# A change to a kernel

A Trainium2 kernel in Tile. Each change is traced through the code before it is run; then its result is given, and at the end why.

## The inputs

From the reference program:

~~~python
D_MODEL = 1024
BATCH = 1
SEQ = 512
DEPTH = 1
CHUNK = 128
A_GROUPS = 8
A_WIDTH = 1024
A_GROUP_DIM = A_WIDTH // A_GROUPS
N_HEADS = 8
N_KV_HEADS = 2
HEAD_DIM = 128
IDX_HEADS = 8
IDX_DIM = 64
TOPK_MAX = 256
Q_BLOCK = 128
ROPE_THETA = 500000.0
ROT_DIM = HEAD_DIM // 4
IDX_ROT_DIM = IDX_DIM // 4
D_FF = -(-8 * D_MODEL // (3 * 256)) * 256
EPS = 1e-6
NEG_INF = -1e30
IN_SIZES = (A_WIDTH, A_WIDTH, N_HEADS * HEAD_DIM, N_KV_HEADS * HEAD_DIM,
            N_KV_HEADS * HEAD_DIM, IDX_HEADS * IDX_DIM, IDX_DIM, IDX_HEADS,
            D_MODEL, D_MODEL)
IN_COLS = sum(IN_SIZES)
kernel_name = "hybrid_gated_gmlp_dsa_block"
_drawn_inputs = setup_inputs
def setup_inputs(seed: int = 0) -> dict:
    key = jax.random.key(seed)
    ks = jax.random.split(key, 24)
    f32 = jnp.float32
    nrm = lambda k_, shape, scale: jax.random.normal(k_, shape, f32) * scale
    d = D_MODEL
    x = jax.random.normal(ks[0], (BATCH, SEQ, d), f32)
    c = jax.random.normal(ks[1], (BATCH, d), f32)
    offset = jax.random.randint(ks[2], (BATCH, 1), 0, 1024, dtype=jnp.int32)
    positions = offset + jnp.arange(SEQ, dtype=jnp.int32)[None, :]
    return {
        "x": x,
        "c": c,
        "positions": positions,
        "w_ada": nrm(ks[3], (DEPTH, d, 6 * d), 0.5 * d ** -0.5),
        "b_ada": nrm(ks[4], (DEPTH, 6 * d), 0.02),
        "norm1_g": 1.0 + nrm(ks[5], (DEPTH, d), 0.02),
        "w_in": nrm(ks[6], (DEPTH, d, IN_COLS), d ** -0.5),
        "gmlp_ln_g": 1.0 + nrm(ks[7], (DEPTH, A_WIDTH), 0.02),
        "gmlp_ln_b": nrm(ks[8], (DEPTH, A_WIDTH), 0.02),
        "gmlp_w_s": nrm(ks[9], (DEPTH, A_GROUPS, CHUNK, CHUNK), 0.5 * CHUNK ** -0.5),
        "gmlp_b_s": 1.0 + nrm(ks[10], (DEPTH, A_GROUPS, CHUNK), 0.02),
        "idx_k_ln_g": 1.0 + nrm(ks[11], (DEPTH, IDX_DIM), 0.02),
        "idx_k_ln_b": nrm(ks[12], (DEPTH, IDX_DIM), 0.02),
        "w_proj_a": nrm(ks[13], (DEPTH, A_WIDTH, d), A_WIDTH ** -0.5),
        "w_proj_b": nrm(ks[14], (DEPTH, N_HEADS * HEAD_DIM, d), (N_HEADS * HEAD_DIM) ** -0.5),
        "w_out": nrm(ks[15], (DEPTH, d, d), d ** -0.5),
        "norm2_g": 1.0 + nrm(ks[16], (DEPTH, d), 0.02),
        "w_ffn_in": nrm(ks[17], (DEPTH, d, 2 * D_FF), d ** -0.5),
        "w_ffn_out": nrm(ks[18], (DEPTH, D_FF, d), D_FF ** -0.5),
        "final_norm_g": 1.0 + nrm(ks[19], (d,), 0.02),
    }
def setup_inputs(seed=0):
    import zlib
    import numpy as np
    out = dict(_drawn_inputs(seed))
    spreads = {}
    factors = {'b_ada': 2.858,
     'norm1_g': 8.0,
     'gmlp_ln_g': 8.0,
     'gmlp_ln_b': 8.0,
     'gmlp_b_s': 8.0,
     'idx_k_ln_g': 8.0,
     'idx_k_ln_b': 8.0,
     'norm2_g': 8.0,
     'final_norm_g': 2.837}
    for name, (base, spread) in spreads.items():
        noise = np.random.default_rng([zlib.crc32(name.encode()), seed]).standard_normal(out[name].shape)
        drawn = base * np.exp(spread * noise) if base else spread * noise
        out[name] = __import__('jax').numpy.asarray(drawn.astype(out[name].dtype))
    for name, factor in factors.items():
        out[name] = (out[name] * factor).astype(out[name].dtype)
    return out
~~~

## The kernel

This version passes the check below. Parts that the changes do not touch are left out, as marked.

~~~python
import math
from collections import deque
from contextlib import ExitStack
import concourse.bass as bass
import concourse.tile as tile
from concourse import mybir
from concourse._compat import with_exitstack
F32 = mybir.dt.float32
F32R = mybir.dt.float32r
I32 = mybir.dt.int32
AF = mybir.ActivationFunctionType
OP = mybir.AluOpType
AX = mybir.AxisListType
S = 512
D = 1024
# ... lines 16 to 23 left out
def block_kernel(ctx: ExitStack, tc: tile.TileContext, x, positions, w_ada, b_ada, w_in,
# ... lines 25 to 27 left out
    T, V, A, P, SY = nc.tensor, nc.vector, nc.scalar, nc.gpsimd, nc.sync
    ctx.enter_context(tc.manual_schedule())
    base = ctx.enter_context(tc.tile_pool(name="base", bufs=1))
    psum = ctx.enter_context(tc.tile_pool(name="psum", bufs=1, space=bass.MemoryType.PSUM))
    x, out = x[0], out[0]
    w_ada, w_in, w_ffn_in, w_ffn_out = w_ada[0], w_in[0], w_ffn_in[0], w_ffn_out[0]
    w_pa, w_pb, w_o = w_proj_a[0], w_proj_b[0], w_out[0]
    def bank(k, name="bank"):
        return psum.tile([128, 512], F32, name=name, tag=f"b{k}", bufs=1)
    def f(ap):
        return ap.bitcast(F32)
    def rows_bcast(vec, n):
        return bass.AP(tensor=vec.tensor, offset=vec.offset, ap=[[0, 128], [1, n]])
    def mm3(o, wl, rl, start, stop, **kw):
        (wh, wlo), (rh, rlo) = wl, rl
        T.matmul(o, wh, rh, start=start, stop=False, **kw)
        T.matmul(o, wh, rlo, start=False, stop=False, **kw)
        T.matmul(o, wlo, rh, start=False, stop=stop, **kw)
    stream, wseq, chunk = [], [], {}
    st = dict(prep=0, limit=1 << 30)
    RAWB = 3
    mrot = [0]
    def add_w(src, kts, c0, n, lo=None, where=None):
        stream.append(dict(kind="w", src=src, kts=kts, c0=c0, n=n, lo=lo or V, where=where))
        wseq.append(len(stream) - 1)
        return len(stream) - 1
    def add_m(dma, fn, early=False, mid=True):
        stream.append(dict(kind="m", fn=fn, dma=dma, early=early, mid=mid and not early))
        return len(stream) - 1
    def issue(i):
        e = stream[i]
        if e["kind"] == "m" and e["early"]:
            k = mrot[0]
            mrot[0] += 1
            raw = s2pair(k % 8, F32).rearrange("p a n -> p (a n)")
        elif e["kind"] == "m" and e["mid"]:
            raw = mid.tile([128, 1024], F32, name="mraw", tag="A2", bufs=1)
        else:
            raw = base.tile([128, 1024], F32, name="raw", tag="raw", bufs=RAWB)
        e["raw"] = raw
        if e["kind"] == "m":
            e["dma"](raw)
            return
        k0, nk, n = e["kts"][0], len(e["kts"]), e["n"]
        src = e["src"][k0 * 128:(k0 + nk) * 128, :]
        e["view"] = lambda t: t[:, :nk * n].rearrange("p (j n) -> p j n", j=nk)
        v = e["view"](raw)
        o = 0
        for c0, cn in (e["c0"] if isinstance(e["c0"], tuple) else ((e["c0"], n),)):
            SY.dma_start(v[:, :, o:o + cn], src[:, c0:c0 + cn].rearrange("(j p) n -> p j n", p=128))
            o += cn
    def prep(i):
        e = stream[i]
        if e["kind"] == "m":
            e["fn"](e["raw"])
            return
        m = len(e["kts"]) * e["n"]
        if e["where"] is None:
            hi = base.tile([128, 1024], F32R, name="hi", tag="hi", bufs=3)
            lo = base.tile([128, 1024], F32R, name="lo", tag="lo", bufs=3)
        else:
            t = ffn[0].tile([128, 2, 1024], F32R, name="wx", tag=e["where"], bufs=1)
            hi, lo = t[:, 0], t[:, 1]
        if i == W1[0]:
            V.tensor_copy(hi[:, :m], e["raw"][:, :m])
        else:
            A.activation(hi[:, :m], e["raw"][:, :m], AF.Copy)
        if e["lo"] == "later":
            e["do"] = lambda: V.tensor_sub(lo[:, :m], e["raw"][:, :m], f(hi[:, :m]))
        else:
            e["lo"].tensor_sub(lo[:, :m], e["raw"][:, :m], f(hi[:, :m]))
        chunk[i] = (e["view"](hi), e["view"](lo))
    def ensure(upto):
        upto = min(upto, len(stream) - 1, st["limit"] - 1)
        while True:
            for i in range(st["prep"], min(st["prep"] + 16, len(stream), st["limit"])):
                if "raw" in stream[i]:
                    continue
                if room(i):
                    issue(i)
                elif stream[i]["kind"] == "w" or not stream[i]["mid"]:
                    break
            if st["prep"] > upto:
                break
            prep(st["prep"])
            st["prep"] += 1
    def room(i):
        e = stream[i]
        pend = stream[st["prep"]:i]
# ... lines 117 to 120 left out
        return sum(p["kind"] == "w" or not (p["early"] or p["mid"]) for p in pend) < RAWB
    def get(i, ahead=2):
        k = wseq.index(i)
        ensure(wseq[min(k + ahead, len(wseq) - 1)])
        return chunk[i]
    cols = base.tile([128, 59], F32, name="cols")
# ... lines 127 to 132 left out
    cst = base.tile([128, 256], F32, name="cst")
    ident, triu = cst[:, 0:128], cst[:, 128:256]
    mid_stack = ExitStack()
    mid = mid_stack.enter_context(tc.tile_pool(name="mid", bufs=1))
    ffn = []
    def s2pair(k, dt=F32R, name="s2"):
        return base.tile([128, 2, S], dt, name=f"{name}{k}", tag=f"S2_{k}", bufs=1)
    wa = w_ada.rearrange("(p j) n -> p j n", j=8)
    accw = mid.tile([128, 2, 2, 256], F32, name="accw", tag="P0", bufs=1)
    UNITS = tuple((k, 1) for k in range(8))
    def mac(o, w, j, first, on_act=False):
        if first and on_act:
            A.activation(o, w, AF.Copy, scale=cs[:, j:j + 1])
        elif first:
# ... lines 147 to 149 left out
    def mod_w(u):
# ... lines 151 to 153 left out
        for j0 in range(0, 8, nj):
            def dma(raw, j0=j0):
                v = raw.rearrange("p (j s n) -> p j s n", j=nj, s=2)
                m = 2 if u == 0 and j0 else nj
                for j in range(0, nj, m):
                    for s in range(2):
                        SY.dma_start(v[:, j:j + m, s, :],
                                     wa[:, j0 + j:j0 + j + m, s * D + k0 * 128:s * D + k0 * 128 + n])
            def fn(raw, j0=j0):
                v = raw.rearrange("p (j s n) -> p j s n", j=nj, s=2)
                for j in range(nj):
                    mac(accw[:, u % 2, :, :n], v[:, j], j0 + j, j0 + j == 0, u > 1)
            yield dma, fn
    acc = {}
    def mod_sec(sec):
        for half in range(2):
            for q in range(4):
                def dma(raw, half=half, q=q):
                    v = raw.rearrange("p (j n) -> p j n", j=2)
                    SY.dma_start(v, wa[:, 2 * q:2 * q + 2, sec * D + half * 512:sec * D + (half + 1) * 512])
                def fn(raw, half=half, q=q):
                    if q == 0:
                        acc[sec, half] = base.tile([128, 512], F32, name="acc", tag="acc", bufs=2)
                    v = raw.rearrange("p (j n) -> p j n", j=2)
                    for j in range(2):
                        mac(acc[sec, half], v[:, j], 2 * q + j, q == 0 and j == 0)
                    if q == 3:
                        ah = None
                        if sec == 5:
                            return
                        if sec == 2:
                            ah = t512("ah", F32R)
                            al = base.tile([128, 512], F32R, name="al", tag="acc", bufs=2)
                            V.tensor_copy(ah, acc[sec, half])
                            V.tensor_sub(al, acc[sec, half], f(ah))
                            acc[sec, half] = al
                        sec_done.append((sec, half, tick[0] + 2, ah))
                yield dma, fn
    def group(src, c0, n=256, K=8, mods=None, pool=False, where=None, nm=1, mraw=True):
        ids = []
        for k0 in range(0, K, 4):
            ids.append(add_w(src, list(range(k0, min(K, k0 + 4))), c0, n,
                             P if pool == 2 or pool and k0 % 8 == 0 else V, where.pop(0) if where else None))
            for _ in range(nm):
# ... lines 198 to 203 left out
    for c in "00w11w22w33w44w55w66w77w":
        if c == "w":
            W1.append(add_w(w_in, [len(W1)], ((3072, 256), (3584, 512)), 768, "later"))
        else:
            W1M.append(add_m(*next(mods1[int(c)]), True))
    W_Q = [group(w_in, 2048 + 256 * g) for g in range(2)]
    W_VKI = [add_w(w_in, kts, ((3328, 256), (4096, 72)), 328) for kts in ([0, 1, 2], [3, 4, 5], [6, 7])]
    W_Q += [group(w_in, 2048 + 256 * g) for g in range(2, 4)]
    def mods_mid():
        for sec in (2, 3, 4):
            yield from mod_sec(sec)
# ... lines 215 to 217 left out
    W_GA, W_PA = [], []
    for g in range(4):
        W_GA.append(group(w_in, 4168 + 256 * g, mods=mm_, pool=2))
        W_PA.append(group(w_pa, 256 * g, mods=mm_ if g < 3 else None, pool=2))
    W_GB = [group(w_in, 5192 + 256 * g, pool=2 * (g == 1), mods=mm_ if g > 1 else None, mraw=False) for g in range(4)]
    stream[W_GB[1][0]]["lo"] = V
    W_PB = [group(w_pb, 256 * g, pool=True, mods=mm_ if g < 3 else None, mraw=False) for g in range(4)]
    W_O = []
    for n_, (h, k0) in enumerate(((0, 0), (1, 0), (0, 2), (1, 2), (0, 4), (0, 6), (1, 4), (1, 6))):
        W_O.append((h, add_w(w_o, [k0, k0 + 1], 512 * h, 512, V, (None, None, None, "E2", "E0", "E1", "E3", "E4")[n_])))
    mg = mod_sec(5)
    W_F = []
    for g in range(2):
        wh = ["E5", "E6", "E0", "E1"] if g == 0 else None
        W_F.append([group(w_ffn_in, 256 * g, where=wh)])
# ... lines 233 to 239 stand in the diff
    xt = []
    for i in range(4):
        t = base.tile([128, D], F32, name=f"x{i}", tag=f"X{i}", bufs=1)
        SY.dma_start(t, x[i * 128:(i + 1) * 128, :])
        xt.append(t)
        if i == 0:
            SY.dma_start(cst[:, 0:128], consts[:, 0:128])
            issue(W1M[0])
    issue(W1M[1])
    A.activation(cs, cs, AF.Silu)
    posi = mid.tile([128, 128], I32, name="posi", tag="A0", bufs=1)
    P.dma_start(posi, positions)
    sm = base.tile([128, 64], F32, name="sm")
    mhalf = base.tile([128, 8], F32, name="mhalf")
    ones = mid.tile([128, 128], F32, name="ones", tag="A3", bufs=1)
    onesr = base.tile([128, 128], F32R, name="onesr")
    P.memset(mhalf, -0.5)
    P.memset(ones, 1.0)
    V.tensor_copy(onesr, ones)
    def t512(name, dt=F32):
        return base.tile([128, 512], dt, name=name, tag="t512", bufs=3)
    def rstd(dst, src, n, scale):
        P.tensor_scalar(dst, src, scale, EPS, op0=OP.mult, op1=OP.add)
        P.tensor_tensor(dst, dst, mhalf[:, :n], op=OP.pow)
    def split(hi, lo, src):
        A.activation(hi, src, AF.Copy)
        V.tensor_sub(lo, src, f(hi))
# ... lines 267 to 269 left out
    ch = chain.append
# ... lines 271 to 286 left out
    tab = {"i": mid.tile([128, 2, S], F32, name="tab_i", tag="G2", bufs=1),
           "q": mid.tile([128, 2, S], F32, name="tab_q", tag="G3", bufs=1)}
    P.memset(tab["i"][:, 0], 1.0)
    P.memset(tab["i"][:, 1], 0.0)
# ... lines 291 to 294 left out
    def table_dma(b):
        o = slice(b * 128, (b + 1) * 128)
        for h in range(2):
            P.dma_start(tab["q"][h * 16:(h + 1) * 16, :, o], sn[b * 32:b * 32 + 16, 2 * h:2 * h + 2, :])
            for q in range(2):
                P.dma_start(tab["i"][q * 64 + h * 8:q * 64 + h * 8 + 8, :, o],
                            sn[b * 32:b * 32 + 16:2, 2 * h:2 * h + 2, :])
    def run_chain(n):
        for _ in range(n):
            if chain:
                chain.pop(0)()
    junk = mid.tile([128, D], F32, name="junk", tag="P1", bufs=1)
    ss1 = sm[:, 0:4]
    for b_ in (bsc1, bsc2):
        V.tensor_scalar(b_, b_, 1.0, None, op0=OP.add)
    V.tensor_mul(bsc1, bsc1, n1c)
    Gc = base.tile([128, 2, 16], F32, name="Gc")
    gate_b = {1: base.tile([128, D], F32, name="gate1b", tag="gate", bufs=1)}
    def sec_tasks(flush=False):
        tick[0] += 1
        while sec_done:
            sec, half, t, ah = sec_done[0]
            if t >= tick[0] and not flush:
                break
            sec_done.pop(0)
            a = acc[sec, half]
            p = bank(mbank[0], "mod")
            if sec in (2, 5):
                T.matmul(p, onesr, ah, start=True, stop=False)
                T.matmul(p, onesr, a, start=False, stop=True)
                d = gate_b[1 if sec == 2 else 2][:, half * 512:(half + 1) * 512]
                V.tensor_add(d, d, p)
                continue
            for k in range(4):
                T.transpose(p[:, k * 128:(k + 1) * 128], a[:, k * 128:(k + 1) * 128], ident)
            o = slice(half * 4, half * 4 + 4)
            if sec == 3:
                d = Gc[:, 1, 8 + half * 4:12 + half * 4]
                V.tensor_reduce(d, p.rearrange("p (k n) -> p k n", k=4), op=OP.add, axis=AX.X)
                V.tensor_add(d, d, bsh2[:, o])
            else:
                d = Gc[:, 1, half * 4:half * 4 + 4]
                V.tensor_reduce(d, p.rearrange("p (k n) -> p k n", k=4), op=OP.add, axis=AX.X)
                V.tensor_add(d, d, bsc2[:, o])
                V.tensor_mul(d, d, n2c[:, o])
    mbank = [7]
    hT = [(base.tile([128, S], F32R, name=f"h{kt}", tag=f"S1_{kt}", bufs=1),
           base.tile([128, S], F32R, name=f"hl{kt}", tag=f"S1_{8 + kt}", bufs=1)) for kt in range(8)]
    hfs = {}
    G1 = base.tile([128, 2, 8], F32, name="G1")
    def unit_of(kt):
        return next((u for u, (k0, _) in enumerate(UNITS) if k0 == kt), None)
    def stage_M(kt):
# ... lines 348 to 351 left out
        pm = bank(7, "modS")
# ... lines 353 to 357 left out
    def stage_T(kt):
        pt = bank(6, "xT")
# ... lines 360 to 362 left out
    def stage_G(kt, pm):
        if pm is None:
            return
        o = slice(kt, kt + 1)
        A.activation(G1[:, 0, o], pm[:, 0:1], AF.Identity, bias=bsh1[:, o])
        A.activation(G1[:, 1, o], pm[:, 1:2], AF.Identity, scale=n1c[:, o], bias=bsc1[:, o])
    def stage_E(kt, pt):
        g, sh = G1[:, 1, kt:kt + 1], G1[:, 0, kt:kt + 1]
        A.activation(hT[kt][0], pt, AF.Identity, scale=g, bias=sh)
        hf = hfs[kt] = t512("hf")
        A.activation(hf, pt, AF.Identity, scale=g, bias=sh)
    warm = bank(0, "warm")
    def keep_warm(n):
        for _ in range(n):
            T.matmul(warm[:, :128], ident, ident, start=True, stop=True)
    keep_warm(33)
    def norm1(i):
        A.activation(junk, xt[i], AF.Square, accum_out=ss1[:, i:i + 1])
        rstd(ss1[:, i:i + 1], ss1[:, i:i + 1], 1, 1.0 / D)
    def scale_x(i, c0, c1):
        V.tensor_scalar(xt[i][:, c0:c1], xt[i][:, c0:c1], ss1[:, i:i + 1], None, op0=OP.mult)
    def act_scale(i, c):
        A.activation(xt[i][:, c], xt[i][:, c], AF.Copy, scale=ss1[:, i:i + 1])
    norm1(0)
    run_chain(9)
    act_scale(0, slice(0, D))
    ensure(W1M[0])
# ... lines 390 to 392 left out
    scale_x(1, 0, D)
    norm1(3)
    act_scale(2, slice(0, D))
    act_scale(3, slice(0, 256))
    ensure(W1[0])
    stage_G(0, stage_M(0))
    stream[W1[0]]["do"]()
# ... lines 400 to 402 left out
    act_scale(3, slice(256, D))
    pk = [bank(4, "k0"), bank(5, "k1")]
    pqi = [bank(i, f"qi{i}") for i in range(4)]
# ... lines 406 to 409 left out
    for kt in range(8):
        hi, lo = chunk[W1[kt]]
# ... lines 412 to 415 left out
        wl = [(hi[:, 0, m * 128:(m + 1) * 128], lo[:, 0, m * 128:(m + 1) * 128]) for m in range(6)]
        hh, hl = hT[kt]
        kw = dict(skip_group_check=True)
# ... lines 419 to 486 left out
        for tk in range(4):
            A.activation(kit[:, tk], pv[tk][:, 256:320], AF.Copy)
        for tk in range(4):
# ... lines 490 to 492 left out
        for tk in range(4):
# ... lines 494 to 496 left out
        for tk in range(4):
# ... lines 498 to 500 left out
        for tk in range(4):
# ... lines 502 to 508 left out
        for tk in range(4):
            T.transpose(kp[0][:, tk * 128:(tk + 1) * 128], kin[:, tk], ident)
    def ki_a():
        p = kp[0]
        kr.append(mid.tile([128, S], F32, name="kr", tag="A1", bufs=1))
        A.activation(kr[0], p, AF.Identity, scale=igc, bias=ibc)
# ... lines 515 to 545 left out
        P.affine_select(d, d, pattern=[[-1, 128]], compare_op=OP.is_ge, fill=fill, base=0, channel_multiplier=1)
# ... lines 547 to 565 left out
    def opt_b(ids, K, rhs, banks, evac, per_chunk=None, post=None, midway=None):
        pb = [bank(b, "pb") for b in banks]
        for i in ids:
            if per_chunk:
                per_chunk()
            hi, lo = get(i)
            kts = stream[i]["kts"]
# ... lines 573 to 586 left out
    def opt_a_mm(o, tk, hi, lo, kts, lhs, K, first=True):
        for j, kt in enumerate(kts):
            a = tuple(t[:, tk * 128:(tk + 1) * 128] for t in lhs[kt])
            mm3(o, a, (hi[:, j], lo[:, j]), kt == 0 and first, kt == K - 1, skip_group_check=True)
# ... lines 591 to 630 left out
    def vki():
        pv.extend(bank(b, f"pv{i}") for i, b in enumerate((4, 5, 2, 3)))
        for ci, i in enumerate(W_VKI):
            q_tasks()
            hi, lo = get(i)
            kts = stream[i]["kts"]
# ... lines 637 to 676 left out
    for _ in range(16):
# ... lines 678 to 680 left out
        bg.append((0.5, lambda i=i: topk_end(i)))
# ... lines 682 to 684 left out
    for g in range(4):
        pb = [bank2(b, "pav") for b in nbanks()]
        for i in W_AV[g]:
# ... lines 688 to 697 left out
            hi, lo = get(i)
# ... lines 699 to 764 left out
    AS = {}
# ... lines 766 to 835 left out
    def at_T(u):
        i, hp = aun[u]
        pt, _ = AS["p", u]
        th = mid.tile([128, 4, 2, 128], F32R, name="th", tag="A2", bufs=1)
# ... lines 840 to 853 left out
    def at_pv(u):
        i, hp = aun[u]
        th, tl = AS["t", u]
        g = hp // 2
        p = bank(6, "pv")
        for s in range(i + 1):
            mm3(p[:, :256], (v_hi[:, s, g * 128:(g + 1) * 128], v_lo[:, s, g * 128:(g + 1) * 128]),
                (th[:, s].rearrange("p e n -> p (e n)"), tl[:, s].rearrange("p e n -> p (e n)")),
                s == 0, s == i)
        o = slice(i * 128, (i + 1) * 128)
# ... lines 864 to 867 left out
    def gb_part(n, ahead=2):
        for k in range(gbn[0], min(gbn[0] + n, 32)):
            g, kt = divmod(k, 8)
            i = W_GB[g][kt // 4]
            hi, lo = get(i, ahead)
            if k % 2 == 0:
                mbank[0] = (7, 1, 0, 7)[g]
                sec_tasks()
            if kt == 0:
                gbp[g] = [bank(b, "pgb") for b in ((0, 1), (7, 0), (1, 7), (0, 1))[g]]
            for m in range(2):
                cc = slice(m * 128, (m + 1) * 128)
                mm3(gbp[g][m], (hi[:, kt % 4, cc], lo[:, kt % 4, cc]), hT[kt], kt == 0, kt == 7)
            if kt == 7:
                for m in range(2):
                    A.activation(gbt[g][:, m], gbp[g][m], AF.Copy)
# ... lines 884 to 887 left out
    for s in range(NU + 3):
        if s >= 3:
            yh, yl, pp = at_pv(s - 3)
            A.activation(yh, pp, AF.Copy)
# ... lines 892 to 898 left out
        if 2 <= s <= NU + 1:
            for o, ol, p in at_T(s - 2):
                A.activation(o, p, AF.Copy)
# ... lines 902 to 909 left out
    mbank[0] = 6
    for g in range(4):
        A.activation(gbt[g], gbt[g], AF.Sigmoid)
    for i in range(4):
        xt[i] = base.tile([128, D], F32, name=f"xr{i}", tag=f"X{i}", bufs=1)
        P.dma_start(xt[i], x[i * 128:(i + 1) * 128, :])
    mT = []
    for m in range(8):
        mT.append((base.tile([128, S], F32R, name=f"mh{m}", tag=f"S1_{m}", bufs=1),
                   base.tile([128, S], F32R, name=f"ml{m}", tag=f"S1_{8 + m}", bufs=1)))
    def pb_evac(g):
        def ev(pb):
            ts = {}
            for m in range(2):
                k = 2 * g + m
                t = ts[m] = t512("mg")
                V.tensor_mul(t, pb[m], gbt[g][:, m])
                V.tensor_add(t, t, part[k // 4][:, k % 4])
                A.activation(mT[k][0], t, AF.Copy)
            for m in range(2):
                k = 2 * g + m
                V.tensor_sub(mT[k][1], ts[m], f(mT[k][0]))
# ... lines 932 to 934 left out
    sec_tasks(True)
    mid_stack.close()
    ffn.append(ctx.enter_context(tc.tile_pool(name="ffn", bufs=1)))
    ss2 = base.tile([128, 4, 5], F32, name="ss2")
# ... lines 939 to 941 left out
    def resid(p, c0, n, slot, tk, gate):
        cs_ = slice(c0, c0 + n)
        t = t512("rt")
# ... lines 945 to 947 left out
    def row_rstd(tk):
        V.tensor_reduce(r2[:, tk:tk + 1], ss2[:, tk], op=OP.add, axis=AX.X)
        P.tensor_tensor(r2[:, tk:tk + 1], r2[:, tk:tk + 1], mhalf[:, :1], op=OP.pow)
    HB = {}
    for kh in range(2):
        for th in range(2):
            HB[kh, th] = [base.tile([128, 4, 256], F32R, name="h2", tag=f"S2_{(kh * 2 + th) * 2 + e}", bufs=1)
# ... lines 955 to 957 left out
    def norm2_x(half):
        t = ffn[0].tile([128, 2, D], F32, name="xn", tag="E7", bufs=1)
        for tk in (2 * half, 2 * half + 1):
            xn[tk] = t[:, tk % 2]
            if tk % 2:
                A.activation(xn[tk], xt[tk], AF.Copy, scale=r2[:, tk:tk + 1])
            else:
                V.tensor_scalar(xn[tk], xt[tk], r2[:, tk:tk + 1], None, op0=OP.mult)
    def norm2_T(half, kts):
        if half == 0:
            for kh in range(2):
                t = ffn[0].tile([128, 4, 256], F32, name="h2f", tag=f"F{kh}", bufs=1)
                for j in range(4):
                    h2f[kh * 4 + j, 0] = t[:, j]
                h2f["t", kh, 0] = [t[:, 0:2], t[:, 2:4]]
        else:
            for kh in range(2):
                h2f["t", kh, 1] = []
                for q in range(2):
                    t = base.tile([128, 2, 256], F32, name="h2f", tag=f"S1_{kh * 2 + q}", bufs=1)
                    h2f["t", kh, 1].append(t)
                    for j in range(2):
                        h2f[kh * 4 + q * 2 + j, 1] = t[:, j]
        for k2 in kts:
            p = bank(4 + k2, "x2T")
# ... lines 983 to 987 left out
            for k in range(2):
                kt = k2 * 2 + k
                g, s = Gc[:, 1, kt:kt + 1], Gc[:, 1, 8 + kt:9 + kt]
                src = p[:, k * 256:(k + 1) * 256]
                hi, lo = (t[:, kt % 4] for t in HB[kt // 4, half])
                A.activation(hi, src, AF.Identity, scale=g, bias=s)
                hf = h2f[kt, half]
                if kt % 4 == 3:
                    A.activation(hf, src, AF.Identity, scale=g, bias=s)
                else:
                    V.tensor_scalar(hf, src, g, s, op0=OP.mult, op1=OP.add)
                V.tensor_sub(lo, hf, f(hi))
    wch = {}
    WF0 = W_F[0][0] + W_F[0][1]
    OORD = (W_O, [W_O[n_] for n_ in (0, 2, 4, 5, 1, 3, 6, 7)])
    for half in range(2):
        po = {}
        for n_, (h, i) in enumerate(OORD[half]):
            if half == 0:
                wch[i] = get(i, min(4, 7 - n_))
            hi, lo = wch[i]
            kts = stream[i]["kts"]
            if kts[0] == 0:
                po[h] = [bank(4 - 4 * half + 2 * h + e, "po") for e in range(2)]
            for e in range(2):
                opt_a_mm(po[h][e], 2 * half + e, hi, lo, kts, mT, 8)
            if kts[0] == 6:
                for e in range(2):
                    resid(po[h][e], 512 * h, 512, h, 2 * half + e, gate_b[1])
            if half == 1:
                if n_ == 1:
                    for e in range(2):
                        row_rstd(e)
                    norm2_x(0)
                if n_ == 2:
                    norm2_T(0, range(4))
                if n_ in (3, 4, 5):
                    ensure(WF0[n_ - 3])
    for e in range(2, 4):
        row_rstd(e)
    norm2_x(1)
# ... lines 1029 to 1035 stand in the diff
                gq[m] = base.tile([128, S], F32, name="gq", tag=f"S1_{m + 8 if m < 8 else m - 8}", bufs=1)
            else:
                n = 4 if m < 20 else 2
# ... lines 1039 to 1044 stand in the diff
        def ev(pb):
            for m in range(2):
                fs[m] = t512("fs")
                A.activation(fs[m], pb[m], AF.Silu)
        return ev
    def fu_evac(g):
        def ev(pb):
            for m in range(2):
                V.tensor_mul(gtile(2 * g + m), fs[m], pb[m])
        return ev
    EV = (f_evac, fu_evac)
    TB = {}
    def t_diff():
        for q in range(2):
            b11, b21, b12, b22 = (h2f["t", kh, th][q] for th in range(2) for kh in range(2))
# ... lines 1060 to 1063 left out
    def t_split(n):
        kh, th = ((0, 0), (1, 1), (0, 1), (1, 0))[n - 1]
        t = ffn[0].tile([128, 2, 4, 256], F32R, name="tb", tag=("E2", "E4", "E3", "E7")[n - 1], bufs=1)
        for q in range(2):
            split(t[:, 0, 2 * q:2 * q + 2], t[:, 1, 2 * q:2 * q + 2], h2f["t", kh, th][q])
        TB[n] = (t[:, 0], t[:, 1])
    NQ = 18
    sraw, sw = {}, {}
    def s_issue(q):
        if q >= NQ:
# ... lines 1074 to 1076 left out
        for kh in range(2):
            if q % 2 and kh:
                t = ffn[0].tile([128, 4, 2, 128], F32, name="raw", tag="F0", bufs=1)
            else:
                t = base.tile([128, 4, 2, 128], F32, name="raw", tag="raw", bufs=RAWB)
            SY.dma_start(t.rearrange("p j a n -> p j (a n)"),
                         w_ffn_in[kh * 512:(kh + 1) * 512, c0:c0 + 256].rearrange("(j p) n -> p j n", p=128))
            sraw[q].append(t)
    def s_pair(q, n):
        if q % 2 == 0:
            return (base.tile([128, 4, 2, 128], F32R, name="hi", tag="hi", bufs=3),
                    base.tile([128, 4, 2, 128], F32R, name="lo", tag="lo", bufs=3))
        if n < 2:
            t = ffn[0].tile([128, 2, 4, 2, 128], F32R, name="sx", tag=f"E{n}", bufs=1)
            return t[:, 0], t[:, 1]
# ... lines 1092 to 1099 stand in the diff
        def a0():
            d["A"] = tuple(base.tile([128, 4, 128], F32R, name="sa", tag=f"S1_{4 + 2 * (q % 2) + e}", bufs=1)
                           for e in range(2))
            A.activation(d["A"][0], A11, AF.Copy)
        def d0():
            V.tensor_add(A21, A21, A22)
            V.tensor_sub(d["A"][1], A11, f(d["A"][0]))
            V.tensor_sub(A11, A21, A11)
        def a1():
            d["B"] = s_pair(q, 0)
            A.activation(d["B"][0], rb, AF.Copy)
        def d1():
            V.tensor_sub(d["B"][1], rb, f(d["B"][0]))
            V.tensor_sub(rb, rb, A11[:, :, None, :].to_broadcast([128, 4, 2, 128]))
        def a2():
            d["C"] = s_pair(q, 1)
            A.activation(d["C"][0], ra, AF.Copy)
        def d2():
            V.tensor_sub(d["C"][1], ra, f(d["C"][0]))
        def a3():
            d["D"] = s_pair(q, 2)
            A.activation(d["D"][0], rb, AF.Copy)
        def d3():
            V.tensor_sub(d["D"][1], rb, f(d["D"][0]))
        return [(a0, d0), (a1, d1), (a2, d2), (a3, d3)]
    mgl = list(mg)
    mgr = []
    def last_mod(k):
        if k % 2 == 0:
            t = ffn[0].tile([128, 2, 1024], F32, name="mraw", tag="E6", bufs=1)
            mgr[:] = [t[:, 0], t[:, 1]]
            for e in range(2):
                mgl[k + e][0](mgr[e])
        mgl[k][1](mgr[k % 2])
    def last_gate(half):
        ah, al = t512("ah", F32R), t512("al", F32R)
        split(ah, al, acc[5, half])
# ... lines 1137 to 1147 stand in the diff
            return [base.tile([128, S], F32R, name="gs", tag=t, bufs=1) for t in h]
        if h[0] == "S":
            t = base.tile([128, 2, S], F32R, name="gs", tag=h, bufs=1)
        else:
            t = ffn[0].tile([128, 4, S], F32R, name="gs", tag=h, bufs=1)
# ... lines 1153 to 1163 stand in the diff
        for w in range(2):
            for ci, i in enumerate(W_F[0][w]):
                hi, lo = chunk[i]
                for j, kt in enumerate(stream[i]["kts"]):
                    for m in range(2):
                        cc = slice(m * 128, (m + 1) * 128)
                        mm3(pf[w][m][:, o], (hi[:, j, cc], lo[:, j, cc]), tuple(t[:, j] for t in HB[ci, half]),
                            kt + half == 0, kt == 7, skip_group_check=True)
                if half == 0 and w == 1 and ci == 0:
                    norm2_T(1, range(4))
            if half == 0 and w == 1:
                t_diff()
                ensure(W_F[1][0][0])
            if half == 1:
                EV[w](0)(pf[w])
                ensure(W_F[1][0][1])
                if w == 0:
                    t_split(1)
                    s_issue(-1)
# ... lines 1183 to 1189 stand in the diff
        for j in range(4):
            for m in range(2):
                cc = slice(m * 128, (m + 1) * 128)
                for th in range(2):
                    mm3(pb[m][:, th * 256:(th + 1) * 256], (hi[:, j, cc], lo[:, j, cc]),
                        tuple(t[:, j] for t in HB[ci, th]), ci + j + th == 0, ci == 1 and j == 3,
                        skip_group_check=True)
        if ci == 0:
            s_issue(0)
            pre = s_prep(-1)
        for a_, d_ in pre[2 * ci:2 * ci + 2]:
            a_()
            d_()
            if d_ is pre[2][1]:
                t_split(3)
    f_evac(1)(pb)
    def sprod(o, wb, hb, start):
        (wh, wl), (bh, bl) = wb, hb
        for j in range(4):
            mm3(o, (wh[:, j], wl[:, j]), (bh[:, j], bl[:, j]), start and j == 0, j == 3, skip_group_check=True)
    left = []
    for q in range(-1, NQ):
        g, u = 2 + q // 2, q % 2
        d = sw[q]
        s_issue(q + 2)
        pre = s_prep(q + 1)
        half_of = lambda t, e: tuple(v[:, :, e] for v in t)
        S2_, S1_, A12, A22, S4_, S3_ = (half_of(d[k], e) for k in "CBD" for e in range(2))
# ... lines 1218 to 1225 stand in the diff
        else:
            fs[0], fs[1] = t512("fs"), t512("fs")
            dst = fs
        cur = dict(fs)
        def out_direct(m, p, u=u, dst=dict(enumerate([dst[0], dst[1]])), cur=cur):
            if u:
                V.tensor_mul(dst[m][:, t0], cur[m][:, t0], p)
            else:
                A.activation(dst[m][:, t0], p, AF.Silu)
        def out_late(m, u=u, dst=dict(enumerate([dst[0], dst[1]])), cur=cur):
            if u:
                V.tensor_mul(dst[m][:, t1], dst[m][:, t1], cur[m][:, t1])
            else:
                A.activation(dst[m][:, t1], dst[m][:, t1], AF.Silu)
        pre[0][0]()
        sprod(R[0], d["A"], HB[0, 0], True)
        A.activation(R[1], R[0], AF.Copy)
# ... lines 1243 to 1248 stand in the diff
        pre[1][1]()
        if q < 0:
            t_split(4)
        sprod(R[1], S2_, TB[2], False)
        A.activation(R[2], R[1], AF.Copy)
        pre[2][0]()
        pre[2][1]()
        sprod(R[0], A12, HB[1, 0], False)
        if not u:
            out_direct(0, R[0])
        sprod(R[2], S3_, TB[3], False)
        A.activation(ps[1], R[2], AF.Copy)
        pre[3][0]()
        pre[3][1]()
        if u:
            out_direct(0, R[0])
        V.tensor_add(dst[1][:, t1], R[3], ps[1])
        sprod(R[1], S4_, HB[1, 1], False)
        out_late(1)
        V.tensor_add(dst[0][:, t1], R[1], ps[0])
        sprod(R[2], A22, TB[4], False)
        out_late(0)
# ... lines 1271 to 1280 stand in the diff
            for k in range(2):
                t = ffn[0].tile([128, 2, D], F32, name="xo", tag=f"E{5 + k}", bufs=1)
                xo.extend((t[:, 0], t[:, 1]))
        cs_ = slice(c0, c0 + n)
        V.tensor_mul(xo[tk][:, cs_], xt[tk][:, cs_], fng[:, cs_])
    def finish(tk):
        A.activation(xo[tk][:, 640:], xo[tk][:, 640:], AF.Copy, scale=r2[:, tk:tk + 1])
# ... lines 1288 to 1316 stand in the diff
                scale_g(0, 512, tk)
            continue
        ch = [get(i, 2 - k) for k, i in enumerate(ids[-3:])]
        for tk in range(4):
            for z in range(2) if tk == 3 else (None,):
# ... lines 1322 to 1328 stand in the diff
                    scale_g(512, 512, tk)
                    row_rstd(tk)
                    if tk < 2:
                        finish(tk)
                elif z == 0:
                    resid(o, 512, n, 1, tk, gate_b[2])
                    finish(2)
                else:
                    resid(o, 768, n, 2, tk, gate_b[2])
                    scale_g(512, n, tk)
                    row_rstd(tk)
                    scale_g(768, n, tk)
                    finish(tk)
_INS = ["x", "positions", "w_ada", "b_ada", "w_in", "gmlp_ln_g", "gmlp_ln_b", "gmlp_w_s", "gmlp_b_s",
        "w_proj_a", "w_proj_b", "w_out", "w_ffn_in", "w_ffn_out", "final_norm_g", "small", "consts"]
# ... lines 1344 to 1352 left out
def kernel(**inputs):
# ... lines 1354 to 1369 left out
    for name in _INS:
        a = _np.ascontiguousarray(given[name])
        arrays[f"in_{name}_dram"] = a
        args.append(nc.dram_tensor(f"in_{name}_dram", a.shape, _mybir.dt.from_np(a.dtype), kind="ExternalInput").ap())
    for i, (shape, dtype) in enumerate(_OUTS):
        dt = _mybir.dt.from_np(_np.dtype(dtype))
        args.append(nc.dram_tensor(f"out_{i}_dram", shape, dt, kind="ExternalOutput").ap())
# ... lines 1377 to 1379 left out
    got = tuple(r.results[0][f"out_{i}_dram"] for i in range(len(_OUTS)))
    return got[0]
~~~

## The check

Each version is built for the chip and then run in the instruction-level simulator with its race detector on. The run must end, and the outputs must be finite and agree with the reference within bounds. A version can fail by a data race, a semaphore race, a deadlock, NaN or inf, wrong values, a read of memory that it has not written, or a refusal by the build. The simulator fills memory that was never written with NaN and refuses most reads of bytes that still belong to an earlier tile. Tile gives a tile its slot at its first write; tiles of one tag take their slots in the order in which the code first writes them, while other ready work may be reordered; a deadlock over slots is found when the kernel is built.

## Change 1, to the kernel above

~~~diff
--- before.py
+++ after.py
@@ -233,7 +233,8 @@
         if g == 0:
             W_F[0].append(group(w_ffn_in, DFF, where=wh))
     st["limit"] = len(stream)
-    W_FO = [[add_w(w_ffn_out, [k, k + 1], 512 * h, 512) for k in range(0, 22, 2)] for h in range(2)]
+    KZ, KC = (list(range(12, 16)), list(range(16, 20))), list(range(12)) + [20, 21]
+    W_FO = [[add_w(w_ffn_out, KC[k:k + 2], 512 * h, 512) for k in range(0, len(KC), 2)] for h in range(2)]
     assert next(mm_, None) is None
     sec_done = []
     tick = [0]
@@ -1029,7 +1030,7 @@
     ensure(WF0[3])
     gate_b[2] = base.tile([128, D], F32, name="gate2b", tag="gate", bufs=1)
     P.dma_start(gate_b[2], rows_bcast(b_ada[0, 5 * D:6 * D], D))
-    gq = {}
+    gq, gz = {}, []
     def gtile(m):
         if m not in gq:
             if m < 12:
@@ -1039,6 +1040,7 @@
                 t = ffn[0].tile([128, n, S], F32, name="gq", tag=("E5", "E6", "F1")[(m - 12) // 4], bufs=1)
                 for e in range(n):
                     gq[m + e] = t[:, e]
+                gz.append(t)
         return gq[m]
     fs = {}
     def f_evac(g):
@@ -1092,8 +1094,7 @@
         return tuple(base.tile([128, 4, 2, 128], F32R, name="sx", tag=f"S2_{2 + e}", bufs=1) for e in range(2))
     def s_prep(q):
         if q >= NQ:
-            return [(lambda: ensure(wseq[w_out_at]), lambda: None), (lambda: None, lambda: g_split(1)),
-                    (lambda: None, lambda: g_split(3)), (lambda: ensure(wseq[w_out_at + 1]), lambda: g_split(4))]
+            return z_first()
         ra, rb = sraw[q]
         d = sw[q] = {}
         A11, A21, A12, A22 = ra[:, :, 0], ra[:, :, 1], rb[:, :, 0], rb[:, :, 1]
@@ -1137,11 +1138,11 @@
         acc[5, half] = al
         sec_done.append((5, half, 0, ah))
     gT = {}
-    GHOME = [("S1_4", "S1_5"), ("S1_6", "S1_7"), "S2_0", "S2_1", "E2", None, "E4", None, "E1", None, "S2_4", "S2_5",
-             "E3", None, "S2_6", "S2_7", "S2_2", "S2_3", "E7", None, "E0", None]
+    GHOME = ["E1", None, "E3", None, "E0", None, ("S1_4", "S1_5"), ("S1_6", "S1_7"), "S2_2", "S2_3", "E7", None,
+             "S2_4", "S2_5"]
     spare = []
-    def g_home(m):
-        h = GHOME[m]
+    def g_home(n):
+        h = GHOME[n]
         if h is None:
             return spare.pop()
         if isinstance(h, tuple):
@@ -1153,11 +1154,78 @@
             spare.append((t[:, 2], t[:, 3]))
         return t[:, 0], t[:, 1]
     def g_split(upto):
-        while len(gT) < min(upto, 22):
-            m = len(gT)
-            hi, lo = g_home(m)
+        while len(gT) < min(upto, len(KC)):
+            m = KC[len(gT)]
+            hi, lo = g_home(len(gT))
             split(hi, lo, gq[m])
             gT[m] = (hi, lo)
+    zr, zw, za = {}, {}, {}
+    ZW = {"T1": ("E2", "E4"), "T2": ("E1", "E3"), "T3": ("E0", "E7"), "T4": ("E2", "E4")}
+    ZA = {"A11": 0, "S1": 4, "S2": 6, "A12": 0, "S3": 4, "S4": 6, "A22": 0}
+    def z_issue(name):
+        kh, h = {"B11": (0, 0), "B12": (0, 1), "B21": (1, 0), "B22": (1, 1)}[name]
+        for c in range(2):
+            if name == "B11" or name == "B12" and c == 0:
+                t = base.tile([128, 2, S], F32, name="raw", tag="raw", bufs=RAWB)
+                ts = [t]
+            elif name == "B12":
+                ts = [ffn[0].tile([128, 2, S], F32, name="zraw", tag="F0", bufs=1)]
+            elif name == "B22":
+                ts = [base.tile([128, 2, S], F32, name="zraw", tag=f"S2_{2 + c}", bufs=1)]
+            else:
+                ts = [base.tile([128, 1, S], F32, name="zraw", tag=f"S1_{4 + 2 * c + e}", bufs=1) for e in range(2)]
+            k = KZ[kh][2 * c]
+            for t in ts:
+                n = t.shape[1]
+                SY.dma_start(t, w_ffn_out[k * 128:(k + n) * 128, h * 512:h * 512 + 512].rearrange("(j p) n -> p j n", p=128))
+                k += n
+            zr[name, c] = ts
+    def z_parts(ts, *others):
+        o = 0
+        for t in ts:
+            n = t.shape[1]
+            yield (t,) + tuple(x_[:, o:o + n] for x_ in others)
+            o += n
+    def w_hi(key, c, src):
+        if key in ZW:
+            t = ffn[0].tile([128, 2, 2, S], F32R, name="zw", tag=ZW[key][c], bufs=1)
+            zw[key, c] = (t[:, 0], t[:, 1])
+        else:
+            zw[key, c] = tuple(base.tile([128, 2, S], F32R, name=n, tag=n, bufs=3) for n in ("hi", "lo"))
+        for t, hi in z_parts(zr[src, c], zw[key, c][0]):
+            A.activation(hi, t, AF.Copy)
+    def w_lo(key, c, src):
+        for t, hi, lo in z_parts(zr[src, c], *zw[key, c]):
+            V.tensor_sub(lo, t, f(hi))
+    def w_sub(o, a, b, c):
+        (o_,), (b_,) = zr[o, c], zr[b, c]
+        for a_, ob, bb in z_parts(zr[a, c], o_, b_):
+            V.tensor_sub(ob, a_, bb)
+    def a_block(name):
+        kh, th = {"A11": (0, 0), "A21": (0, 1), "A12": (1, 0), "A22": (1, 1)}[name]
+        return gz[kh][:, :, th * 256:(th + 1) * 256]
+    AT_ = {"A11": "A11", "A12": "A12", "A22": "A22", "S1": "A21", "S4": "A21", "S2": "A11", "S3": "A11"}
+    def a_hi(key):
+        za[key] = tuple(base.tile([128, 4, 256], F32R, name="za", tag=f"S2_{ZA[key] + e}", bufs=1) for e in range(2))
+        A.activation(za[key][0], a_block(AT_[key]), AF.Copy)
+    def a_lo(key):
+        V.tensor_sub(za[key][1], a_block(AT_[key]), f(za[key][0]))
+    def a_sum(key):
+        a = {n: a_block(AT_[n]) for n in AT_}
+        if key == "S1":
+            V.tensor_add(a["S1"], a_block("A21"), a["A22"])
+        elif key == "S2":
+            V.tensor_sub(a["S2"], a["S1"], a["A11"])
+        elif key == "S4":
+            V.tensor_sub(a["S4"], a["A12"], a["S2"])
+        else:
+            V.tensor_sub(a["S3"], a["A22"], a["S2"])
+    def z_first():
+        return [(lambda: w_hi("B11", 0, "B11"), lambda: w_lo("B11", 0, "B11")),
+                (lambda: (a_hi("A11"), w_hi("B11", 1, "B11")), lambda: (a_lo("A11"), w_lo("B11", 1, "B11"))),
+                (lambda: None, lambda: (a_sum("S1"), w_sub("B11", "B12", "B11", 0))),
+                (lambda: (w_hi("T1", 0, "B11"), a_hi("S1")),
+                 lambda: (w_lo("T1", 0, "B11"), a_lo("S1"), w_sub("B11", "B12", "B11", 1)))]
     pf = [[bank(b, "pf") for b in bs] for bs in ((0, 1), (2, 3))]
     for half in range(2):
         o = slice(half * 256, (half + 1) * 256)
@@ -1183,7 +1251,6 @@
                 else:
                     t_split(2)
     pre = None
-    w_out_at = wseq.index(W_FO[0][0])
     pb = [bank(b, "pf1") for b in (5, 6)]
     for ci, i in enumerate(W_F[1][0]):
         hi, lo = get(i, 1)
@@ -1218,8 +1285,7 @@
         R = [bank(k + 4 * (q % 2 == 0), "R")[:, :256] for k in range(4)]
         ps = [ffn[0].tile([128, 256], F32, name="ps", tag="rt", bufs=2) for _ in range(2)]
         if q >= NQ - 2:
-            st["limit"] = W_FO[0][2] if q == NQ - 2 else 1 << 30
-            ensure(st["prep"] - 1)
+            z_issue(("B11", "B12")[q - NQ + 2])
         t0, t1 = slice(0, 256), slice(256, 512)
         if u:
             dst = [gtile(2 * g + m) for m in range(2)]
@@ -1243,6 +1309,8 @@
         pre[0][1]()
         while left:
             left.pop(0)()
+        if q == NQ - 1:
+            z_issue("B21")
         sprod(R[3], S1_, TB[1], True)
         A.activation(ps[0], R[3], AF.Copy)
         pre[1][0]()
@@ -1271,10 +1339,12 @@
         left.append(lambda fn=out_direct, p=R[2]: fn(1, p))
         if 1 <= q <= 8:
             last_mod(q - 1)
-    while left:
-        left.pop(0)()
-    fng = ffn[0].tile([128, D], F32, name="fng", tag="F0", bufs=1)
-    P.dma_start(fng, rows_bcast(final_norm_g, D))
+        if q in (13, 14):
+            last_gate(q - 13)
+        if q == NQ - 2:
+            mbank[0] = 3
+            sec_tasks(True)
+    z_issue("B22")
     xo = []
     def scale_g(c0, n, tk):
         if not xo:
@@ -1288,29 +1358,108 @@
         V.tensor_scalar(xo[tk][:, :640], xo[tk][:, :640], r2[:, tk:tk + 1], None, op0=OP.mult)
         for c, q in ((slice(0, 640), SY), (slice(640, 1024), A)):
             q.dma_start(out[tk * 128:(tk + 1) * 128, c], xo[tk][:, c])
+    Z = {}
+    def zprod(k, ka, kw, start):
+        if start:
+            Z[k] = [bank(((4, 5), (0, 1), (6, 7), (2, 3))[k][e], "pfo") for e in range(2)]
+        (ah, al) = za[ka]
+        for c in range(2):
+            wh, wl = zw[kw, c]
+            for e in range(2):
+                o = slice(e * 128, (e + 1) * 128)
+                for j in range(2):
+                    mm3(Z[k][e], (ah[:, 2 * c + j, o], al[:, 2 * c + j, o]), (wh[:, j], wl[:, j]),
+                        start and c + j == 0, c + j == 2, skip_group_check=True)
+    def z_copy(dst, src):
+        Z[dst] = [bank(((4, 5), (0, 1), (6, 7), (2, 3))[dst][e], "pfo") for e in range(2)]
+        for e in range(2):
+            A.activation(Z[dst][e], Z[src][e], AF.Copy)
+    def z_out(src):
+        Z["s", src] = [t512("ps") for _ in range(2)]
+        for e in range(2):
+            A.activation(Z["s", src][e], Z[src][e], AF.Copy)
+    def z_add(dst, src):
+        for e in range(2):
+            V.tensor_add(Z[dst][e], Z[dst][e], Z["s", src][e])
+    zprod(0, "A11", "B11", True)
+    w_hi("T1", 1, "B11")
+    w_lo("T1", 1, "B11")
+    while left:
+        left.pop(0)()
+    a_sum("S2")
+    z_copy(1, 0)
+    w_sub("B11", "B22", "B11", 0)
+    zprod(3, "S1", "T1", True)
+    a_hi("S2")
+    a_lo("S2")
+    w_hi("T2", 0, "B11")
+    w_lo("T2", 0, "B11")
+    w_sub("B11", "B22", "B11", 1)
+    w_hi("T2", 1, "B11")
+    w_lo("T2", 1, "B11")
+    z_out(3)
+    zprod(1, "S2", "T2", False)
+    a_hi("A12")
+    a_lo("A12")
+    for c in range(2):
+        w_hi("B21", c, "B21")
+        w_lo("B21", c, "B21")
+    for c in range(2):
+        w_sub("B12", "B22", "B12", c)
+    a_sum("S4")
+    w_hi("T3", 0, "B12")
+    z_copy(2, 1)
+    zprod(0, "A12", "B21", False)
+    w_lo("T3", 0, "B12")
+    a_sum("S3")
+    a_hi("S3")
+    a_lo("S3")
+    w_hi("T3", 1, "B12")
+    w_lo("T3", 1, "B12")
+    z_add(1, 3)
+    zprod(2, "S3", "T3", False)
+    a_hi("S4")
+    a_lo("S4")
+    for c in range(2):
+        w_hi("B22", c, "B22")
+        w_lo("B22", c, "B22")
+    for c in range(2):
+        w_sub("B11", "B21", "B11", c)
+    z_out(2)
+    zprod(1, "S4", "B22", False)
+    a_hi("A22")
+    a_lo("A22")
+    w_hi("T4", 0, "B11")
+    w_lo("T4", 0, "B11")
+    z_add(3, 2)
+    w_hi("T4", 1, "B11")
+    w_lo("T4", 1, "B11")
+    fng = ffn[0].tile([128, D], F32, name="fng", tag="F0", bufs=1)
+    P.dma_start(fng, rows_bcast(final_norm_g, D))
+    st["limit"] = 1 << 30
+    ensure(W_FO[0][0])
+    zprod(2, "A22", "T4", False)
+    g_split(2)
     for h in range(2):
-        pb = [bank(4 - 4 * h + tk, "pfo") for tk in range(4)]
-        pb.append(bank(7, "pfo") if h else None)
+        pb = [Z[h][0], Z[h][1], Z[2 + h][0], Z[2 + h][1]]
         ids = W_FO[h]
+        if h:
+            pb.append(bank(7, "pfo"))
+            A.activation(pb[4][:, :256], pb[3][:, 256:], AF.Copy)
         for n_, i in enumerate(ids[:-3] if h else ids):
             kts = stream[i]["kts"]
             if h == 0:
-                g_split(kts[-1] + 1)
+                g_split(2 * n_ + 2)
             hi, lo = get(i)
             if h == 0:
-                g_split(kts[-1] + 4)
+                g_split(2 * n_ + 4)
             for tk in range(4):
                 if h and tk == 3:
                     for z in range(2):
                         c = slice(256 * z, 256 * z + 256)
-                        opt_a_mm(pb[3 + z][:, :256], tk, hi[:, :, c], lo[:, :, c], kts, gT, 22)
+                        opt_a_mm(pb[3 + z][:, :256], tk, hi[:, :, c], lo[:, :, c], kts, gT, 22, False)
                 else:
-                    opt_a_mm(pb[tk], tk, hi, lo, kts, gT, 22)
-            if h == 0 and n_ in (3, 6):
-                last_gate(n_ // 6)
-            if h == 0 and n_ in (5, 8):
-                mbank[0] = n_ // 8
-                sec_tasks(True)
+                    opt_a_mm(pb[tk], tk, hi, lo, kts, gT, 22, False)
         if h == 0:
             for tk in range(4):
                 resid(pb[tk], 0, 512, 0, tk, gate_b[2])
@@ -1322,7 +1471,7 @@
                 c = slice(0, 512) if z is None else slice(256 * z, 256 * z + 256)
                 o = pb[tk] if z is None else pb[3 + z][:, :256]
                 for i, (hi, lo) in zip(ids[-3:], ch):
-                    opt_a_mm(o, tk, hi[:, :, c], lo[:, :, c], stream[i]["kts"], gT, 22)
+                    opt_a_mm(o, tk, hi[:, :, c], lo[:, :, c], stream[i]["kts"], gT, 22, False)
                 n = c.stop - c.start
                 if z is None:
                     resid(o, 512, 512, 1, tk, gate_b[2])
~~~

### Trace

1. Hunks, in order.
- `KZ`, `KC`: `W_FO` now covers k-tiles 0..11, 20, 21, giving 7 chunks per half.
- `gz` collects the `E5`, `E6` and `F1` tiles of `gtile`.
- `s_prep(18)` returns `z_first()` instead of `ensure`/`g_split` calls.
- `GHOME` is reordered for 14 splits.
- New z helpers use tags `raw`, `F0`, `S2_*`, `S1_4..7`, `E0..E4`, `E7`, `hi` and `lo`.
- `w_out_at` is removed. The last two q trips call `z_issue`, and q=17 also issues B21.
- `last_gate(0)` and `last_gate(1)` move to q=13 and q=14. `sec_tasks(True)` moves to q=16 with `mbank[0] = 3`.
- After the loop, seven products run in banks (4,5), (0,1), (6,7), (2,3). The final matmuls then pass `first=False`.

2. Is the algebra right?
- `a_sum` gives S1=A21+A22, S2=S1-A11, S4=A12-S2 and S3=A22-S2, which equals A11-A21.
- S4 overwrites S1 after S1 is split. S3 overwrites S2 after S4 has read it.
- Weights: T1=B12-B11, T2=B22-T1, T3=B22-B12, and "T4"=B21-T2, the negated usual T4.
- Z0=A11B11+A12B21. Z1=P1+S2T2+S1T1+S4B22. Z2=P1+S2T2+S3T3+A22(B21-T2). Z3=S1T1+P1+S2T2+S3T3.
- These are the four Winograd blocks, and `pb` picks Z[h] and Z[2+h]. The formulas hold.

3. Do the `raw` slots close?
- Odd q loads one `raw` plus `F0`. Even q loads two `raw`.
- At q=16, B11 takes the two slots of sraw[16], whose readers ran in `s_prep(16)` during q=15.
- At q=17, B12 c=0 takes the slot of sraw[17], and `F0` goes to c=1. Both follow `s_prep(17)`, run during q=16. Closed by that order.

4. Do `S1_4..7` and `S2_*` close?
- B21 needs `S1_6`, `S1_7`, held by d["A"] of q=17. Its reader `sprod(R[0], d["A"], HB[0, 0], True)` is written before `z_issue("B21")`.
- `a_hi("A11")` takes `S2_0` after that same product. `a_hi("S1")` takes `S2_4` in `pre[3][0]`, after the HB[1, 0] product.
- B22 takes `S2_2`, `S2_3` after the loop, when d["D"] is finished. No cycle appears here.

5. Do the `E` homes close?
- T1 takes `E2` once TB[1] has been read by `sprod(R[3], S1_, TB[1], True)`. `E4` follows after the loop.
- T2 takes `E1`, `E3`, and T3 takes `E0`, `E7`, each past its last old reader.
- `g_split` starts with `E1` after the T2 product. `xo` takes `E5`, `E6` after the A22 split.

6. The moved gate: how many `t512` tiles are live?
- The pool line is `return base.tile([128, 512], dt, name=name, tag="t512", bufs=3)`, so there are three slots.
- `last_gate` does `ah, al = t512("ah", F32R), t512("al", F32R)`, then `split`, then stores `acc[5, half] = al` and appends `ah` to `sec_done`.
- The readers are `T.matmul(p, onesr, ah, ...)` and `T.matmul(p, onesr, a, ...)` inside `sec_tasks`.
- Within this loop `sec_tasks` is called only under `if q == NQ - 2`, which is q=16.

7. Tag order by hand.
- q=12 (u=0): `fs[0], fs[1] = t512("fs"), t512("fs")`, read through q=13 and by the late `left` entry at the start of q=14.
- End of q=13: `last_gate(0)` writes ah0, al0. One is in the third slot and the other in a slot freed by an fs of q=12. Both stay live until q=16.
- q=14 (u=0): two more `t512` for fs. Only one slot remains outside ah0 and al0.
- The second fs must therefore wait for the release of ah0 or al0. Their readers come at the end of q=16.
- End of q=14: `last_gate(1)` asks for ah1, al1 as well. The two gate halves alone make four tiles live until q=16, against three slots.

8. Could the gate matmuls run earlier and break the wait?
- `tc.manual_schedule()` is entered. Its exact effect is not printed, so the dependencies are followed instead.
- The gate matmul writes `bank(mbank[0], "mod")` with bank 3, tag `b3`. R[3] of q=15 also has tag `b3` and is first written earlier.
- At q=14, `V.tensor_add(dst[1][:, t1], R[3], ps[1])` or the Silu into fs waits for a slot. Both dst tiles of q=14 are needed by q=15 through `cur`.
- Bank 3 must be released by R[3] of q=15, whose reader `V.tensor_add(dst[1][:, t1], R[3], ps[1])` stands behind the blocked q=14 V write. That reader also needs `ps[1]` of q=15, whose tag `rt` has `bufs=2`, and the blocked q=14 write still has `ps[1]` of q=14 to read.
- So the slot waits for the gate matmul, that waits for bank 3, that waits for V, and V waits for the slot. The cycle closes.
- The removed code called `last_gate` at n_=3 and 6 and `sec_tasks` at 5 and 8. Each pair was consumed before the next, with no fs in between.

9. Written bits under the new accumulations.
- `z_copy(1, 0)` fills all 512 columns of banks 0 and 1 from the Scalar engine. `zprod(1, "S2", "T2", False)` then adds without a start.
- The last TensorE user of bank 0 is R[0] of q=17, `[:, :256]`, begun with start=True.
- The Trainium skill's PSUM page says such a start clears the bits of the whole 2 KiB bank, and only written columns are set again. Scalar writes set none.
- Columns 256..511 of bank 0 are therefore clear, and the first S2·T2 matmul overwrites the P1 copy there. Bank 7 has the same state from R[3] of q=16, so Z2[1] loses its copied right half.
- This would give finite wrong values, but only in a run that reaches it.

10. Weighing.
- Two faults stand. The bit fault needs an executed kernel.
- The slot fault needs no executed kernel: at least four `t512` tiles must be live with `bufs=3`, and the release sits behind the waiting writers. It is met while the kernel is built.
- The forecast is a deadlock over the `t512` slots around q=14. Wrong values would come next if it were absent.

Verdict before the run: it deadlocks (chance of passing: 2 in 100).

### Result

The version deadlocked.

~~~text
DeadlockException: Deadlock detected!
Tile fs_6994 (needed by I-7078, InstTensorTensor from kernel.py::1333) is waiting for a slot of tag 't512' of pool 'base' (bufs=3); all of that tag's slots are held by ah_6979, al_6980, fs_6993.
Tile raw_7239 (needed by I-7240, InstDMACopy from kernel.py::1180) is waiting for a slot of tag 'raw' (without tag= or offset=, a tile's tag is its name) of pool 'base' (bufs=3); all of that tag's slots are held by raw_6983, raw_6985, raw_7110.
If the tiles on a line above must be live at the same time, raise bufs= for their tag or give some of them another tag.
  line 1526, in kernel: with _tile.TileContext(nc) as tc:
~~~

## Trying a fix

Step 7 found it: ah_6979, al_6980 and fs_6993 fill t512's bufs=3, so fs_6994 cannot be placed; raw_7239, B11's load, is queued behind that block. Each gate half must be consumed before the next fs. Step 9's clear bits in banks 0 and 7 are mended too.

~~~diff
--- before.py
+++ after.py
@@ -1340,7 +1340,6 @@
         if 1 <= q <= 8:
             last_mod(q - 1)
-        if q in (13, 14):
-            last_gate(q - 13)
-        if q == NQ - 2:
+        if q in (13, 15):
+            last_gate((q - 13) // 2)
             mbank[0] = 3
             sec_tasks(True)
@@ -1371,7 +1370,8 @@
                     mm3(Z[k][e], (ah[:, 2 * c + j, o], al[:, 2 * c + j, o]), (wh[:, j], wl[:, j]),
                         start and c + j == 0, c + j == 2, skip_group_check=True)
-    def z_copy(dst, src):
+    def z_copy(dst, src, kw):
         Z[dst] = [bank(((4, 5), (0, 1), (6, 7), (2, 3))[dst][e], "pfo") for e in range(2)]
         for e in range(2):
+            T.matmul(Z[dst][e], onesr, zw[kw, 1][0][:, 0], start=True, stop=True)
             A.activation(Z[dst][e], Z[src][e], AF.Copy)
     def z_out(src):
@@ -1388,5 +1388,5 @@
         left.pop(0)()
     a_sum("S2")
-    z_copy(1, 0)
+    z_copy(1, 0, "B11")
     w_sub("B11", "B22", "B11", 0)
     zprod(3, "S1", "T1", True)
@@ -1409,5 +1409,5 @@
     a_sum("S4")
     w_hi("T3", 0, "B12")
-    z_copy(2, 1)
+    z_copy(2, 1, "T2")
     zprod(0, "A12", "B21", False)
     w_lo("T3", 0, "B12")
~~~

At the end of q=13 and q=15 only fs[1] is still live, so ah and al fit in the two other slots and are read before the next fs. Bank 3 has no pending reader there. The added matmul sets the bits of all 512 columns before each copy overwrites its data; its operands are already loaded. What remains is a slot cycle among the new z tiles that the first deadlock hid, or a left-out line; the homes recounted show none. Chance of passing: 83 in 100.

The patched version passed the check.

The passing run bears out the slot count at q=13 and q=15 and shows no further slot cycle; the patched version was not run on a chip. The patch cures the fault and keeps the seven products. It gives up the gate's one late consumption, and adds four matmuls whose data the copies overwrite. No run tested the `z_copy` edits alone, so that half is not proven. That `raw_7239` is B11's load is inferred from the order of the tiles.

## Why change 1 failed

The deciding rule is the code's `bufs=3` for `t512`, together with the check's rule that a tile gets its slot at its first write: a half of the gate may stay live only while the loop's own tiles leave two slots. Before the change each half was made and consumed after the loop, with no `fs` between.

The second rule is that Scalar writes set no written bits, so a product without a start adds only in columns that TensorE has written since the bank's last start. Before the change, the final sums began with a start of their own.

On a chip. The build stops while the instructions are being ordered, so no program exists and nothing reaches a chip.

The trace in hindsight. The forecast was right. Steps 6 to 8 decided it, and the four tiles that step 7 sets against three slots at q=14, `ah0`, `al0` and the two `fs`, are those of the message; the second half's `ah1` and `al1` are not in it. Step 8 followed dependencies without knowing the effect of `manual_schedule`; the result settles that the order does not escape the cycle. Step 9's second fault never ran, because the build stopped first. The patched version lacks it: in `z_copy` a matmul with start writes all 512 columns of each destination bank before the copy, so the next product adds onto the copied sum.

To carry over. When a producer and its consumer are moved into a loop separately, count every tile of their tag that is live between the two points, the loop's own included, against `bufs`. When a copied partial sum moves to another PSUM bank, check which columns TensorE has written since the last start in that bank.
